# A change to a kernel

A Trainium2 kernel in raw Bass. Each change is traced through the code before it is run; then its result is given, and at the end why.

## The inputs

From the reference program:

~~~python
D_MODEL = 1024
BATCH = 1
SEQ = 1024
DEPTH = 1
EPS = 1e-6
A_WIDTH = 768
A_GROUPS = 4
A_GROUP_DIM = A_WIDTH // A_GROUPS
CHUNK = 128
B_PATTERNS = ((128, 1), (512, 4), (2048, 16))
B_GROUPS = len(B_PATTERNS)
B_HEADS_PER_GROUP = 4
B_HEADS = B_GROUPS * B_HEADS_PER_GROUP
B_HEAD_DIM = 64
B_QKV_WIDTH = B_HEADS * B_HEAD_DIM
B_OUT_WIDTH = B_HEADS_PER_GROUP * B_HEAD_DIM
BLOCK = 128
MEM_LEN = 256
M_HEADS = 4
M_HEAD_DIM = 128
M_WIDTH = M_HEADS * M_HEAD_DIM
N_BRANCHES = 3
REL_BUCKETS = 32
REL_MAX_DISTANCE = 2048
IN_SIZES = (A_WIDTH, A_WIDTH, A_WIDTH,
            B_QKV_WIDTH, B_QKV_WIDTH, B_QKV_WIDTH, B_OUT_WIDTH,
            M_WIDTH, M_WIDTH,
            N_BRANCHES * D_MODEL)
IN_TOTAL = sum(IN_SIZES)
_first_inputs = first_inputs
_narrow_inputs = first_inputs
SSM_GROUP = 16
SSM_GROUPS = D_MODEL // 64
SSM_WIDTH = SSM_GROUPS * SSM_GROUP
SSM_STATE = 64
DIFF_HEADS = D_MODEL // 256
DIFF_HEAD_DIM = 64
SWA_Q_HEADS = D_MODEL // 256
WINDOW = 128
def setup_inputs(seed=0):
    out = dict(first_inputs(seed))
    for name, value in second_inputs(seed + 1).items():
        if name != "x":
            out[name + "_2"] = value
    return out
def setup_inputs(seed=0):
    import zlib
    import numpy as np
    out = dict(_drawn_inputs(seed))
    spreads = {}
    factors = {'norm_gain_2': 4.228,
     'ssm_lam_re_2': 64.0,
     'ssm_lam_im_2': 13.908,
     'ssm_log_step_2': 4.008,
     'ssm_b_re_2': 3.707,
     'ssm_b_im_2': 34.595,
     'ssm_c_re_2': 3.7,
     'ssm_c_im_2': 30.508,
     'ssm_d_2': 3.159,
     'glu_w_2': 3.814,
     'glu_b_2': 8.0,
     'diff_subln_2': 8.0,
     'swa_sinks_2': 64.0}
    for name, (base, spread) in spreads.items():
        noise = np.random.default_rng([zlib.crc32(name.encode()), seed]).standard_normal(out[name].shape)
        drawn = base * np.exp(spread * noise) if base else spread * noise
        out[name] = __import__('jax').numpy.asarray(drawn.astype(out[name].dtype))
    for name, factor in factors.items():
        out[name] = (out[name] * factor).astype(out[name].dtype)
    return out
~~~

## The kernel

This version passes the check below. Parts that the changes do not touch are left out, as marked.

~~~python
import math
from contextlib import ExitStack
import numpy as np
import concourse.bass as bass
from concourse import mybir
ALU = mybir.AluOpType
ACT = mybir.ActivationFunctionType
AX_X = mybir.AxisListType.X
F32 = mybir.dt.float32
I32 = mybir.dt.int32
F32R = mybir.dt.float32r
P = 128
D = 1024
S = 1024
KT = D // P
TT = S // P
# ... lines 17 to 19 left out
MEM = 256
# ... lines 21 to 27 left out
        self.nc, self.stack = nc, stack
        self.psum = stack.enter_context(nc.psum_tensor("psum", [P, 8, HALF], F32))
        self.names, self.sems = 0, []
    def sb(self, stack, name, shape, dt=F32):
        self.names += 1
        return stack.enter_context(self.nc.sbuf_tensor(f"{name}_{self.names}", shape, dt))
# ... lines 34 to 41 left out
def bank(core, first, count=2):
    return core.psum[:, first:first + count, :].rearrange("p a b -> p (a b)")
# ... lines 44 to 64 left out
    def __init__(self, core, stack, tiles, double=()):
# ... lines 66 to 179 left out
def stage_norm_transpose(core, tiles, src, gain, shift, dst, ident, eps, from_sbuf=False, ahead=None, room=None):
    nc = core.nc
    with ExitStack() as stack:
# ... lines 183 to 202 left out
        with nc.Block(no_gpsimd_drain=True) as block:
            @block.sync
            def _(sp):
                if from_sbuf:
                    if ahead:
                        ahead.ahead_load(sp)
                    return
                for t in range(tiles):
                    if t >= 2:
                        sp.wait_ge(scaled, t - 1)
                        sp.wait_ge(summed, t - 1)
                    sp.dma_start(rows[t], src[t]).then_inc(x_loaded[t % 2], 16)
                    if ahead and t == 1:
                        ahead.ahead_load(sp)
            def split(act, t):
                act.wait_ge(moved if shift is None else shifted, t + 1)
                act.copy(dst[:, HI, :, t * P:(t + 1) * P], whole[:, t % 2, :, :]).then_inc(high, 1)
            @block.scalar
            def _(act):
                for t in range(tiles):
                    if not from_sbuf:
                        act.wait_ge(x_loaded[t % 2], 16 * (t // 2 + 1))
                    if t >= 1:
                        act.wait_ge(summed, t)
                    act.activation(sq, rows[t], ACT.Square,
                                   accum_out=ssq[:, t:t + 1]).then_inc(summed, 1)
                    act.wait_ge(summed, t + 1)
                    act.activation(std[:, t:t + 1], ssq[:, t:t + 1], ACT.Sqrt,
                                   bias=eps[:, 0:1], scale=1.0 / D).then_inc(rooted, 1)
                    if t >= 2:
                        split(act, t - 2)
                    if ahead and t == 3:
                        ahead.ahead_high(act)
                split(act, tiles - 2)
                split(act, tiles - 1)
            @block.gpsimd
            def _(pool):
                for t in range(tiles):
                    pool.wait_ge(high, t + 1)
                    pool.tensor_tensor(dst[:, LO, :, t * P:(t + 1) * P], whole[:, t % 2, :, :],
                                       dst[:, HI, :, t * P:(t + 1) * P].bitcast(F32), ALU.subtract).then_inc(low, 1)
            def move(dve, t):
                dve.wait_ge(turned, t + 1)
                part = whole[:, t % 2, :, :]
                if t >= 2:
                    dve.wait_ge(high, t - 1)
                    dve.wait_ge(low, t - 1)
                dve.tensor_tensor(part, bank(core, 2 * (t % 2)).rearrange("p (k s) -> p k s", k=KT),
                                  gain.unsqueeze(2).to_broadcast([P, KT, P]), ALU.mult).then_inc(moved, 1)
                if shift is not None:
                    dve.wait_ge(moved, t + 1)
                    dve.tensor_tensor(part, part, shift.unsqueeze(2).to_broadcast([P, KT, P]),
                                      ALU.add).then_inc(shifted, 1)
            @block.vector
            def _(dve):
                for t in range(tiles):
                    dve.wait_ge(rooted, t + 1)
                    dve.reciprocal(rstd[:, t:t + 1], std[:, t:t + 1]).then_inc(inverted, 1)
                    dve.wait_ge(inverted, t + 1)
                    if t >= 2:
                        dve.wait_ge(turned, t - 1)
                    dve.tensor_scalar(xn[:, t % 2, :], rows[t], rstd[:, t:t + 1], None,
                                      ALU.mult).then_inc(scaled, 1)
                    if t >= 1:
                        move(dve, t - 1)
                    if ahead and t == 4:
                        ahead.ahead_low(dve)
                move(dve, tiles - 1)
                dve.wait_ge(low, tiles)
            @block.tensor
            def _(pe):
                for t in range(tiles):
                    pe.wait_ge(scaled, t + 1)
                    if t >= 2:
                        pe.wait_ge(moved, t - 1)
                    for k in range(KT):
                        last = pe.transpose(bank(core, 2 * (t % 2))[:, k * P:(k + 1) * P],
                                            xn[:, t % 2, k * P:(k + 1) * P], ident)
                    last.then_inc(turned, 1)
def stage_heads(core, n, src, tokens, w, same, scale, norm_col, dst, eps, room=None):
# ... lines 283 to 289 stand in the diff
        if room is None:
            room = core.sb(stack, "squares_roots", [P, 2, tokens])
        sq, rs = room[:, 0, :], room[:, 1, :]
        projected = core.sem("projected")
        squared = core.sem("squared")
        summed = core.sem("summed")
        rooted = core.sem("rooted")
        inverted = core.sem("inverted")
        normed = core.sem("normed")
        def dense(u):
            return bank(core, 2 * u)[:, 0:tokens]
        sums = bank(core, 4)[:, 0:tokens]
        with nc.Block(no_gpsimd_drain=True) as block:
            @block.sync
            def _(sp):
                w.fetch(sp)
            @block.tensor
            def _(pe):
                def sum_squares(i, u, second):
                    pe.wait_ge(squared, 2 * i + u)
                    if not second:
                        pe.wait_ge(rooted, 2 * i + (u - 1))
                    for h in halves:
                        last = pe.matmul(sums[:, h], same, sq[:, h], start=True, stop=True)
                    last.then_inc(summed, 1)
                def tile(i, u, first, last):
                    w.ready(pe, i, u)
                    if not first:
                        pe.wait_ge(normed, 2 * i + (u - 1))
                    for m, h in enumerate(halves):
                        for tiles in (range(early), range(early, KT)):
                            done = product(pe, dense(u)[:, h], w.lhs(u), lambda part, k: src[:, part, k, h], tiles)
                            if m == 0 and tiles[0] == 0 and not (first and u == 0):
                                sum_squares(i, u, first)
                    done.then_inc(projected, 1)
                walk(pe, n, tile)
                sum_squares(n // 2, 0, False)
            @block.scalar
            def _(act):
                def tile(i, u, first, last):
                    act.wait_ge(projected, 2 * i + (u + 1))
                    if not (first and u == 0):
                        act.wait_ge(summed, 2 * i + u)
                    act.activation(sq[:, :], dense(u), ACT.Square).then_inc(squared, 1)
                    if not last:
                        w.split_high(act, i + 1, u)
                    act.wait_ge(summed, 2 * i + (u + 1))
                    if not (first and u == 0):
                        act.wait_ge(normed, 2 * i + u)
                    act.activation(rs[:, :], sums, ACT.Sqrt, bias=eps[:, 0:1],
                                   scale=scale).then_inc(rooted, 1)
                w.first_high(act)
                walk(act, n, tile)
            @block.vector
            def _(dve):
                def tile(i, u, first, last):
                    if not last:
                        w.split_low(dve, i + 1, u)
                    dve.wait_ge(rooted, 2 * i + (u + 1))
                    dve.reciprocal(rs[:, :], rs[:, :]).then_inc(inverted, 1)
                    dve.wait_ge(inverted, 2 * i + (u + 1))
                    dve.scalar_tensor_tensor(out=tile_of(dst, 2 * i + u),
                                             in0=dense(u), scalar=norm_col(2 * i + u),
                                             in1=rs[:, :], op0=ALU.mult, op1=ALU.mult).then_inc(normed, 1)
                w.first_low(dve)
                walk(dve, n, tile)
def stage_rows(core, src_units, weights, ncols, ahead=None):
    nc = core.nc
    with ExitStack() as stack:
        w = weights if isinstance(weights, SplitMatrix) else SplitMatrix(core, stack, weights, ncols)
        made = core.sem("rows_made")
        kept = [core.sem("rows_kept_dve"), core.sem("rows_kept_act")]
        with nc.Block(no_gpsimd_drain=True) as block:
            @block.sync
            def _(sp):
                w.fetch(sp)
                if ahead:
                    ahead.ahead_load(sp)
            @block.tensor
            def _(pe):
# ... lines 370 to 396 left out
def feature_weights(core, stack, groups, double=()):
    return SplitTiles(core, stack, [(g.n, g.weights) for g in groups], double)
# ... lines 399 to 413 left out
def stage_features(core, src, groups, w=None, ahead=None, beside=()):
# ... lines 415 to 425 left out
        def between(method, engine, body, after=False):
# ... lines 427 to 543 left out
def stage_attention(core, units, ident, width_max=256):
    nc = core.nc
    n = len(units)
    with ExitStack() as stack:
# ... lines 548 to 551 left out
        total = core.sb(stack, "total", [P, 2, 4])
        inv = core.sb(stack, "inv", [P, 2, 4])
# ... lines 554 to 563 left out
        stored = core.sem("stored")
# ... lines 565 to 572 left out
        with nc.Block(no_gpsimd_drain=True) as block:
            @block.tensor
            def _(pe):
                def scores(u):
                    d = units[u]
# ... lines 578 to 584 left out
                def turn(u):
                    d = units[u]
# ... lines 587 to 596 left out
                def mix(u):
                    d = units[u]
# ... lines 599 to 601 left out
                    if u >= 2:
                        pe.wait_ge(stored, u - 1)
# ... lines 604 to 617 left out
            def _(dve):
                def step(ins):
                    steps[0] += 1
                    ins.then_inc(small, 1)
                    dve.wait_ge(small, steps[0])
                def maxima(u):
                    d = units[u]
# ... lines 625 to 629 left out
                    if d["bias"] is None:
                        step(dve.tensor_reduce(m, S_(u)[:, :, 0:d["width"]], AX_X, ALU.max))
                    else:
# ... lines 633 to 636 left out
                        step(last)
                    if d["sink"] is not None:
                        step(dve.tensor_tensor(m, m, d["sink"], ALU.max))
                        step(dve.tensor_tensor(extra[:, s, :], d["sink"], m, ALU.subtract))
                    dve.tensor_scalar(low[:, s, :], m, -1.0, None, ALU.mult).then_inc(maxed, 1)
                def weights(u):
                    d = units[u]
# ... lines 644 to 647 left out
                    if d["sink"] is not None:
                        step(dve.tensor_tensor(total[:, s, :], total[:, s, :], extra[:, s, :], ALU.add))
                    step(dve.reciprocal(inv[:, s, :], total[:, s, :]))
                    for h in range(4):
                        w = p[:, s, h, 0:d["width"]]
                        last = dve.tensor_scalar(w, w, inv[:, s, h:h + 1], None, ALU.mult)
                    last.then_inc(weighted, 1)
                def move(u):
                    d = units[u]
# ... lines 657 to 661 left out
                def store(u):
                    dve.wait_ge(mixed, u + 1)
                    dst, view = units[u]["store"]
                    if units[u]["keep"]:
                        dve.tensor_copy(dst, view(O_(u))).then_inc(stored, 1)
                    else:
                        dve.tensor_tensor(dst, view(O_(u)), dst, ALU.mult).then_inc(stored, 1)
# ... lines 669 to 678 left out
            def _(act):
                def move(u):
                    d = units[u]
# ... lines 682 to 686 left out
                def exps(u):
                    d = units[u]
                    s = u % 2
                    sums = d["keep"][1] if d["keep"] else total[:, s, :]
# ... lines 691 to 712 left out
def window_units(qkT, v, oT, table, table16, maxima, sums):
    units = []
    for g in range(3):
        for t in range(TT):
# ... lines 717 to 747 left out
            units.append(dict(width=width, q=q, k=k, bias=bias, sink=None, values=values, out=out,
                              store=(dst, view), keep=(maxima[:, at:at + 4], sums[:, at:at + 4])))
    return units
def stage_combine(core, maxima, sums, oT, ybT, ident, sel):
    nc = core.nc
    with ExitStack() as stack:
# ... lines 754 to 767 left out
        with nc.Block(no_gpsimd_drain=True) as block:
# ... lines 769 to 788 left out
            def _(dve):
                done = [0]
                def step(ins):
                    done[0] += 1
                    ins.then_inc(chain, 1)
                    dve.wait_ge(chain, done[0])
# ... lines 795 to 802 left out
                step(dve.tensor_tensor(top[:, :], m[:, 0, :], m[:, 1, :], ALU.max))
                step(dve.tensor_tensor(top[:, :], top[:, :], m[:, 2, :], ALU.max))
# ... lines 805 to 808 left out
                step(dve.tensor_tensor(l, l, m, ALU.mult))
                step(dve.tensor_tensor(top[:, :], l[:, 0, :], l[:, 1, :], ALU.add))
                step(dve.tensor_tensor(top[:, :], top[:, :], l[:, 2, :], ALU.add))
                step(dve.reciprocal(top[:, :], top[:, :]))
# ... lines 813 to 815 left out
                for n in range(6):
# ... lines 817 to 822 left out
                    if g > 0:
                        dve.wait_ge(used, n + 1)
                        step(dve.tensor_tensor(y, y, prod[:, :], ALU.add))
                    if g == 2:
                        step(dve.tensor_tensor(ybT[:, pair, :], ybT[:, pair, :], y, ALU.mult))
# ... lines 828 to 831 left out
def stage_gated_values(core, src, weights, wide_dram, wide, vv, eps):
    nc = core.nc
    width = A_WIDTH // 2
    with ExitStack() as stack:
# ... lines 836 to 849 left out
        with nc.Block(no_gpsimd_drain=True) as block:
# ... lines 851 to 885 left out
            def _(dve):
                steps = [0]
                def step(ins):
                    steps[0] += 1
                    ins.then_inc(chain, 1)
                    dve.wait_ge(chain, steps[0])
                w.split_low(dve)
                for t in range(TT):
# ... lines 894 to 896 left out
                    step(dve.tensor_tensor(mean[:, s:s + 1], part[:, s, 0:1], part[:, s, 1:2], ALU.add))
                    step(dve.tensor_scalar(mean[:, s:s + 1], mean[:, s:s + 1], 1 / A_WIDTH, None, ALU.mult))
                    x = act_v[:, s, :]
                    step(dve.tensor_scalar(x, x, mean[:, s:s + 1], None, ALU.subtract))
# ... lines 901 to 903 left out
                    step(dve.reciprocal(rstd[:, s:s + 1], rstd[:, s:s + 1]))
                    step(dve.scalar_tensor_tensor(out=vv[:, t, :], in0=x, scalar=rstd[:, s:s + 1],
# ... lines 906 to 1047 left out
def stage_output(core, yT, weights, base_tile, gate, dst, final=None):
    nc = core.nc
    with ExitStack() as stack:
# ... lines 1051 to 1059 left out
        if final:
# ... lines 1061 to 1070 left out
            stored = [core.sem("final_stored") for _ in range(2)]
        tokens = lambda t: yT[:, :, t * P:(t + 1) * P]
        with nc.Block(no_gpsimd_drain=True) as block:
            @block.sync
            def _(sp):
# ... lines 1076 to 1081 left out
                if final:
                    sp.dma_start(gain[:, :], final_gain).then_inc(gain_loaded, 16)
                    for t in range(TT):
                        sp.wait_ge(scaled, t + 1)
                        sp.dma_start(out_tiles[t], rows_out[:, t % 2, :]).then_inc(stored[t % 2], 16)
                    for s in stored:
# ... lines 1088 to 1122 left out
            def _(dve):
# ... lines 1124 to 1127 left out
                def scale(t):
                    dve.wait_ge(rooted, t + 1)
                    dve.reciprocal(stat[:, 1, t:t + 1], stat[:, 1, t:t + 1]).then_inc(inverted, 1)
                    dve.wait_ge(inverted, t + 1)
                    if t >= 2:
                        dve.wait_ge(stored[t % 2], 16 * (t // 2))
# ... lines 1134 to 1162 left out
        self.core, self.cond_cols, self.ada, self.ada_b, self.gate_b = core, cond_cols, ada, ada_b, gate_b
# ... lines 1164 to 1228 left out
class SsmMatrices(Beside):
# ... lines 1230 to 1257 left out
    def gpsimd(self, pool):
# ... lines 1259 to 1261 left out
        def step(ins):
            steps[0] += 1
            ins.then_inc(chain, 1)
            pool.wait_ge(chain, steps[0])
        def tt(out, a, b, op):
            step(pool.tensor_tensor(out, a, b, op))
        def ts(out, a, s1, op1, s2=None, op2=ALU.bypass):
            if s2 is None:
                step(pool.tensor_scalar(out, a, s1, None, op1))
            else:
                step(pool.tensor_scalar(out, a, s1, s2, op1, op2))
# ... lines 1273 to 1279 left out
        def exponential(out, x, k, r):
# ... lines 1281 to 1290 left out
            step(pool.tensor_copy(whole[:, :], k))
# ... lines 1292 to 1295 left out
        step(pool.tensor_copy(d_cols[:, :], dd))
# ... lines 1297 to 1320 left out
        step(pool.memset(c, -1.0))
# ... lines 1322 to 1340 left out
        step(pool.tensor_copy(powers[:, 0, 0, :], pre[:, 8, :]))
        step(pool.tensor_copy(powers[:, 1, 0, :], pim[:, 8, :]))
# ... lines 1343 to 1357 left out
        step(pool.memset(G[:, :, P:2 * P], 0.0))
# ... lines 1359 to 1362 left out
        step(pool.tensor_copy(G[:, :, 7 * N:8 * N], B))
# ... lines 1364 to 1483 left out
                        dve.tensor_tensor(later, later,
                                          bank(core, a, 1).rearrange("p (g s) -> p g s", g=4)[:, :, 0:P - 2 ** k],
                                          ALU.add).then_inc(x_new, 1)
def stage_ssm_output(core, Y, scratch_y, glu_dram, glu_b, yT):
    nc = core.nc
    N = SSM_GROUPS
    with ExitStack() as stack:
        ys = core.sb(stack, "ssm_ys", [P, 2, S])
        sig = core.sb(stack, "ssm_sig", [P, 2, S])
        w = core.sb(stack, "glu_w", [P, 2, 2 * P])
        saved = core.sem("y_saved")
        loaded = core.sem("y_loaded")
        mapped = core.sem("y_mapped")
        made = core.sem("glu_made")
        opened = core.sem("glu_opened")
        gated = core.sem("glu_gated")
        with nc.Block(no_gpsimd_drain=True) as block:
            @block.sync
            def _(sp):
                sp.dma_start(w[:, :, :], glu_dram).then_inc(loaded, 16)
                for t in range(8):
                    sp.dma_start(scratch_y[:, :, t, :].rearrange("g h c -> h g c"),
                                 Y[N * t:N * t + N, :, :]).then_inc(saved, 16)
                sp.wait_ge(saved, 128)
                for j in range(2):
                    sp.dma_start(ys[:, j, :], scratch_y[8 * j:8 * j + 8].rearrange("g h t c -> (g h) (t c)"))\
                      .then_inc(loaded, 16)
            @block.scalar
            def _(act):
                act.wait_ge(loaded, 48)
                act.activation(ys[:, :, :], ys[:, :, :], ACT.Gelu_apprx_tanh).then_inc(mapped, 1)
                for m in range(2):
                    act.wait_ge(made, m + 1)
                    act.activation(sig[:, m, :], bank(core, 2 * m), ACT.Sigmoid,
                                   bias=glu_b[:, m:m + 1]).then_inc(opened, 1)
            @block.tensor
            def _(pe):
                pe.wait_ge(mapped, 1)
                for m in range(2):
                    for h in range(2):
                        for k in range(2):
                            last = pe.matmul(bank(core, 2 * m + h, 1), w[:, k, m * P:(m + 1) * P],
                                             ys[:, k, h * HALF:(h + 1) * HALF], start=(k == 0), stop=(k == 1))
                    last.then_inc(made, 1)
            @block.vector
            def _(dve):
                for m in range(2):
                    dve.wait_ge(opened, m + 1)
                    dve.tensor_tensor(sig[:, m, :], ys[:, m, :], sig[:, m, :], ALU.mult).then_inc(gated, 1)
                    dve.wait_ge(gated, m + 1)
                    by_chunk = yT[:, m, :].rearrange("p (c t) -> p c t", t=8)
                    dve.tensor_tensor(by_chunk, by_chunk, sig[:, m, :].rearrange("p (t c) -> p c t", t=8),
                                      ALU.mult)
def stage_diff_tables(core, lam_dram, neg_lam):
    nc = core.nc
    with ExitStack() as stack:
        rows = core.sb(stack, "lam_rows", [P, 4, 64])
        prod = core.sb(stack, "lam_prod", [P, 64])
        dots = core.sb(stack, "lam_dots", [P, 2])
        loaded = core.sem("lam_loaded")
        dotted = core.sem("lam_dotted")
        exped = core.sem("lam_exped")
        with nc.Block(no_gpsimd_drain=True) as block:
            @block.sync
            def _(sp):
                sp.dma_start(rows[:, :, :], lam_dram).then_inc(loaded, 16)
            @block.vector
            def _(dve):
                dve.wait_ge(loaded, 16)
                for i in range(2):
                    dve.tensor_tensor_reduce(prod[:, :], rows[:, 2 * i, :], rows[:, 2 * i + 1, :], 1.0, 0.0,
                                             ALU.mult, ALU.add, dots[:, i:i + 1]).then_inc(dotted, 1)
                    dve.wait_ge(dotted, i + 1)
                dve.wait_ge(exped, 1)
                dve.tensor_tensor(neg_lam[:, :], dots[:, 1:2], dots[:, 0:1], ALU.subtract).then_inc(dotted, 1)
                dve.wait_ge(dotted, 3)
                dve.tensor_scalar(neg_lam[:, :], neg_lam[:, :], -LAM_INIT, None, ALU.add)
            @block.scalar
            def _(act):
                act.wait_ge(dotted, 2)
# ... lines 1564 to 1570 stand in the diff
        bias = core.sb(stack, "alibi", [P, 2, D])
        p = core.sb(stack, "diff_p", [P, 3, 2, D])
        pT = core.sb(stack, "diff_pT", [P, 2, D])
# ... lines 1574 to 1580 stand in the diff
        maxed = core.sem("diff_maxed")
        small = core.sem("diff_small")
        exped = core.sem("diff_exped")
        weighted = core.sem("diff_weighted")
        turned = core.sem("diff_turned")
        moved_act = core.sem("diff_moved_act")
        moved_dve = core.sem("diff_moved_dve")
        mixed = core.sem("diff_mixed")
        stored = core.sem("diff_stored")
        def place(b):
            return HALF * (b % 2) + P * (b // 2)
        with nc.Block(no_gpsimd_drain=True) as block:
            @block.sync
            def _(sp):
                sp.dma_start(far[:, :], far_dram).then_inc(far_loaded, 16)
                for there, into in loads:
                    sp.dma_start(into[:], there).then_inc(loaded, 16)
                sp.wait_ge(loaded, 16 * len(loads))
            @block.tensor
            def _(pe):
                def scores(u):
                    h, t = units[u]
                    width = (t + 1) * P
                    if u >= 1:
                        pe.wait_ge(maxed, u)
                    for c0 in range(0, width, HALF):
                        cw = min(HALF, width - c0)
                        for m in range(2):
                            rows = slice(64 * m, 64 * m + 64)
                            last = pe.matmul(bank(core, 2 * m)[:, c0:c0 + cw], qT[rows, h, t * P:(t + 1) * P],
                                             kT[rows, h, c0:c0 + cw], start=True, stop=True)
                    last.then_inc(scored, 1)
                def turn(u):
                    h, t = units[u]
                    pe.wait_ge(weighted, u + 1)
                    if u >= 1:
                        pe.wait_ge(moved_act, u)
                        pe.wait_ge(moved_dve, u)
                    for b in range(t + 1):
                        last = pe.transpose(bank(core, 4)[:, place(b):place(b) + P],
                                            p[:, u % 3, 0, b * P:(b + 1) * P], ident)
                    last.then_inc(turned, 1)
                def mix(u):
                    h, t = units[u]
                    pe.wait_ge(moved_act, u + 1)
                    pe.wait_ge(moved_dve, u + 1)
                    if u >= 2:
                        pe.wait_ge(stored, u - 1)
                    for b in range(t + 1):
                        last = pe.matmul(bank(core, 6 + u % 2, 1)[:, 0:P], pT[:, u % 2, place(b):place(b) + P],
                                         v[:, b, h * P:(h + 1) * P], start=(b == 0), stop=(b == t))
                    last.then_inc(mixed, 1)
                for u in range(n + 3):
                    if u < n:
                        scores(u)
                    if 2 <= u < n + 2:
                        turn(u - 2)
                    if u >= 3:
                        mix(u - 3)
            @block.vector
            def _(dve):
                steps = [0]
                def step(ins):
                    steps[0] += 1
                    ins.then_inc(small, 1)
                    dve.wait_ge(small, steps[0])
                def slopes(h):
                    step(dve.tensor_scalar(bias[:, h % 2, :], far[:, :], 2.0 ** -(5 + h), None, ALU.mult))
                def maxima(u):
# ... lines 1650 to 1656 stand in the diff
                        dve.wait_ge(turned, u - 2)
                    for m in range(2):
                        last = dve.tensor_tensor_reduce(
                            p[:, u % 3, m, 0:width], bank(core, 2 * m)[:, 0:width], bias[:, h % 2, D - width:D],
                            1.0, -3e38, ALU.add, ALU.max, top[:, s, m:m + 1])
                    step(last)
                    dve.tensor_scalar(low[:, s, :], top[:, s, :], -1.0, None, ALU.mult).then_inc(maxed, 1)
                def weights(u):
                    h, t = units[u]
# ... lines 1666 to 1676 stand in the diff
                    dve.wait_ge(turned, u + 1)
                    if u >= 2:
                        dve.wait_ge(mixed, u - 1)
                    if t == 0:
                        dve.sem_inc(moved_dve, 1)
                        return
                    odd = (t + 1) // 2 * P
                    dve.tensor_copy(pT[:, u % 2, HALF:HALF + odd],
                                    bank(core, 5, 1)[:, 0:odd]).then_inc(moved_dve, 1)
# ... lines 1686 to 1693 stand in the diff
                        weights(u - 1)
                    if u < n:
                        maxima(u)
                    if 2 <= u < n + 2:
                        move(u - 2)
                    if u >= 4:
                        store(u - 4)
            @block.scalar
            def _(act):
                def move(u):
                    h, t = units[u]
                    act.wait_ge(turned, u + 1)
                    if u >= 2:
                        act.wait_ge(mixed, u - 1)
                    even = (t + 2) // 2 * P
                    act.copy(pT[:, u % 2, 0:even], bank(core, 4, 1)[:, 0:even]).then_inc(moved_act, 1)
                def exps(u):
                    h, t = units[u]
                    s = u % 2
                    width = (t + 1) * P
                    act.wait_ge(maxed, u + 1)
                    if u >= 2:
                        act.wait_ge(weighted, u - 1)
                    for m in range(2):
                        last = act.activation(p[:, u % 3, m, 0:width], p[:, u % 3, m, 0:width], ACT.Exp,
                                              bias=low[:, s, m:m + 1], accum_out=total[:, s, m:m + 1])
                    last.then_inc(exped, 1)
                for u in range(n + 2):
                    if u < n:
                        exps(u)
                    if u >= 2:
                        move(u - 2)
def stage_diff_norm(core, o, subln, ident, eps, yT):
    nc = core.nc
    with ExitStack() as stack:
        sq = core.sb(stack, "dn_sq", [P, TT * 512])
        r = core.sb(stack, "dn_r", [P, 4 * TT])
        sub = core.sb(stack, "dn_sub", [P, 1])
        squared = core.sem("dn_squared")
        rooted = core.sem("dn_rooted")
        chain = core.sem("dn_chain")
        scaled = core.sem("dn_scaled")
        turned = core.sem("dn_turned")
        moved = core.sem("dn_moved")
        heads = lambda a: a.rearrange("p (h d) -> p h d", d=P)
        with nc.Block(no_gpsimd_drain=True) as block:
            @block.vector
            def _(dve):
                dve.tensor_scalar(sub[:, :], subln, 1.0 - LAM_INIT, None, ALU.mult).then_inc(chain, 1)
                flat = o.rearrange("p t d -> p (t d)")
                dve.tensor_tensor(sq[:, :], flat, flat, ALU.mult).then_inc(chain, 1)
                dve.wait_ge(chain, 2)
                dve.tensor_reduce(r[:, :], heads(sq[:, :]), AX_X, ALU.add).then_inc(squared, 1)
                dve.wait_ge(rooted, 1)
                dve.reciprocal(r[:, :], r[:, :]).then_inc(chain, 1)
                dve.wait_ge(chain, 3)
                for t in range(TT):
                    dve.tensor_tensor(heads(o[:, t, :]), heads(o[:, t, :]),
                                      r[:, 4 * t:4 * t + 4].unsqueeze(2).to_broadcast([P, 4, P]),
                                      ALU.mult).then_inc(scaled, 1)
                for t in range(TT):
                    dve.wait_ge(turned, t + 1)
                    y = yT[:, 2:6, t * P:(t + 1) * P]
                    dve.scalar_tensor_tensor(out=y, in0=heads(bank(core, t % 4, 1)), scalar=sub[:, 0:1], in1=y,
                                             op0=ALU.mult, op1=ALU.mult).then_inc(moved, 1)
            @block.scalar
            def _(act):
                act.wait_ge(squared, 1)
                act.activation(r[:, :], r[:, :], ACT.Sqrt, bias=eps[:, 0:1], scale=1 / P).then_inc(rooted, 1)
            @block.tensor
            def _(pe):
                for t in range(TT):
                    pe.wait_ge(scaled, t + 1)
                    if t >= 4:
                        pe.wait_ge(moved, t - 3)
                    for h in range(4):
                        last = pe.transpose(bank(core, t % 4, 1)[:, h * P:(h + 1) * P],
                                            o[:, t, h * P:(h + 1) * P], ident)
                    last.then_inc(turned, 1)
def stage_swa_inputs(core, far_dram, table, v, ident):
# ... lines 1774 to 1805 left out
def first_block(core, A, const, cols, x1, later, dbg):
# ... lines 1807 to 1810 left out
    with ExitStack() as out_stack:
        mergedT = core.sb(out_stack, "mergedT", [P, KT, S])
        stack = out_stack.enter_context(ExitStack())
# ... lines 1814 to 1857 left out
        with ExitStack() as m_stack:
# ... lines 1859 to 1871 left out
            units = [dict(width=MEM, q=[mqT[:, h, t * P:(t + 1) * P] for h in range(4)],
# ... lines 1873 to 1877 left out
            stage_attention(core, units, ident)
# ... lines 1879 to 1893 left out
def second_block(core, A, const, cols, x1, later, out, dbg):
# ... lines 1895 to 1899 left out
    with ExitStack() as stack:
# ... lines 1901 to 1910 left out
        with ExitStack() as h_stack:
# ... lines 1912 to 1938 left out
            units = []
            for t in range(TT):
                width = 256 if t else P
                rows = [slice(64 * (n // 2), 64 * (n // 2) + 64) for n in range(4)]
                units.append(dict(
# ... lines 1944 to 1953 left out
            stage_attention(core, units, ident)
# ... lines 1955 to 1961 left out
        with ExitStack() as d_stack:
            neg_lam = core.sb(d_stack, "neg_lam", [P, 1])
            stage_diff_tables(core, A["lam"], neg_lam)
            o = core.sb(d_stack, "diff_o", [P, TT, 512])
            stage_diff_attention(core, qT, kT, v, A["far"], neg_lam[:, 0:1], ident, o,
# ... lines 1967 to 1980 left out
        core = Core(nc, stack)
# ... lines 1982 to 2030 left out
    return np.ascontiguousarray(np.stack(stacks, axis=1))
# ... lines 2032 to 2034 left out
    I = {k: np.asarray(v) for k, v in inputs.items()}
# ... lines 2036 to 2097 left out
~~~

## The check

Each version is built for the chip and then run in the instruction-level simulator with its race detector on. The run must end, and the outputs must be finite and agree with the reference within bounds. A version can fail by a data race, a semaphore race, a deadlock, NaN or inf, wrong values, a read of memory that it has not written, or a refusal by the build. The simulator fills memory that was never written with NaN and refuses most reads of bytes that still belong to an earlier tile.

## Change 1, to the kernel above

~~~diff
--- before.py
+++ after.py
@@ -283,7 +283,7 @@
     nc = core.nc
     width = min(tokens, HALF)
     halves = [slice(h * width, (h + 1) * width) for h in range(tokens // width)]
-    early = 4
+    early = 1
     with ExitStack() as stack:
         if not isinstance(w, SplitTiles):
             w = SplitTiles(core, stack, [(n, w)])
@@ -1564,7 +1564,7 @@
                 act.activation(dots[:, :], dots[:, :], ACT.Exp).then_inc(exped, 1)
 def stage_diff_attention(core, qT, kT, v, far_dram, neg_lam, ident, out, loads):
     nc = core.nc
-    units = [(h, t) for h in range(4) for t in range(TT)]
+    units = [(h, t if h % 2 == 0 else TT - 1 - t) for h in range(4) for t in range(TT)]
     n = len(units)
     with ExitStack() as stack:
         far = core.sb(stack, "far", [P, D])
@@ -1574,7 +1574,7 @@
         top = core.sb(stack, "diff_top", [P, 2, 2])
         low = core.sb(stack, "diff_low", [P, 2, 2])
         total = core.sb(stack, "diff_total", [P, 2, 2])
-        inv = core.sb(stack, "diff_inv", [P, 2, 2])
+        inv = core.sb(stack, "diff_inv", [P, 8, 2])
         far_loaded = core.sem("far_loaded")
         loaded = core.sem("later_inputs_loaded")
         scored = core.sem("diff_scored")
@@ -1650,7 +1650,7 @@
                     h, t = units[u]
                     s = u % 2
                     width = (t + 1) * P
-                    if t == 0:
+                    if u % TT == 0:
                         slopes(h)
                     dve.wait_ge(scored, u + 1)
                     if u >= 3:
@@ -1666,11 +1666,11 @@
                     s = u % 2
                     width = (t + 1) * P
                     dve.wait_ge(exped, u + 1)
-                    step(dve.reciprocal(inv[:, s, :], total[:, s, :]))
-                    step(dve.tensor_scalar(inv[:, s, 1:2], inv[:, s, 1:2], neg_lam, None, ALU.mult))
+                    step(dve.reciprocal(inv[:, u % 8, :], total[:, s, :]))
+                    ratio = inv[:, u % 8, 1:2]
+                    step(dve.tensor_scalar(ratio, ratio, neg_lam, total[:, s, 0:1], ALU.mult, ALU.mult))
                     p1, p2 = p[:, u % 3, 0, 0:width], p[:, u % 3, 1, 0:width]
-                    step(dve.tensor_scalar(p2, p2, inv[:, s, 1:2], None, ALU.mult))
-                    dve.scalar_tensor_tensor(out=p1, in0=p1, scalar=inv[:, s, 0:1], in1=p2, op0=ALU.mult,
+                    dve.scalar_tensor_tensor(out=p1, in0=p2, scalar=ratio, in1=p1, op0=ALU.mult,
                                              op1=ALU.add).then_inc(weighted, 1)
                 def move(u):
                     h, t = units[u]
@@ -1686,8 +1686,8 @@
                 def store(u):
                     h, t = units[u]
                     dve.wait_ge(mixed, u + 1)
-                    dve.tensor_copy(out[:, t, h * P:(h + 1) * P], bank(core, 6 + u % 2, 1)[:, 0:P])\
-                       .then_inc(stored, 1)
+                    dve.tensor_scalar(out[:, t, h * P:(h + 1) * P], bank(core, 6 + u % 2, 1)[:, 0:P],
+                                      inv[:, u % 8, 0:1], None, ALU.mult).then_inc(stored, 1)
                 dve.wait_ge(far_loaded, 16)
                 for u in range(n + 4):
                     if 1 <= u <= n:
~~~

### Trace

1. The hunks, in order.
- `early = 4` becomes `early = 1` in `stage_heads`. It moves the cut in each projection tile (dense banks 0-3) at which `sum_squares` (banks 4-5) is issued. Semaphores near it: squared, rooted, summed.
- `units` in `stage_diff_attention`: odd heads now walk t from 7 down to 0. It touches widths, the `t == 0` branch and the columns of `out`.
- `inv` grows from [P, 2, 2] to [P, 8, 2].
- The `slopes(h)` guard becomes `u % TT == 0`; this touches the `bias` slots.
- `weights`: the reciprocal goes to slot u % 8, ratio takes two pointer scalars, the scaling of p2 is dropped, and p1 = p2 * ratio + p1.
- `store`: the copy becomes a multiply by `inv[:, u % 8, 0:1]`, from bank 6 or 7.

2. `early`. The tile ranges become range(1) and range(1, 8), so k = 0 and then k = 1..7: every k once, in order. The call `sum_squares` fires when `m == 0 and tiles[0] == 0`, once per tile after the first, as before. Does it hit an open accumulation group? The open group is in `bank(core, 2 * u)`, banks 0-3, and sums is `bank(core, 4)`. The Trainium skill (PSUM page) says that first_mm clears bits only in the bank that it writes, so the dense group survives. The body of `product` is left out; the printed call passes only the range, and k = 0 still lies in the first range.

3. Can the earlier `sum_squares` deadlock? It waits for squared 2i + u, which ACT raises for the previous tile after that tile's projected. That increment hangs on `done`, issued by PE one tile earlier. Its rooted wait is 2i + u - 1, the tile before that, which needs a summed already issued. For tile 2 (i=1, u=0): squared 2 needs projected 2, summed 1 and `split_high` for the earlier slot. `w.ready` stands before the call in both versions, so it adds no new edge. The ACT wait for summed 2 is met by this call. The wait only falls earlier in the same tile, and nothing on the other engines waits for k = 1..3 alone. No cycle.

4. Units by number: u=7 is (0,7), u=8 is (1,7), u=15 is (1,0), u=16 is (2,0), u=23 is (2,7), u=24 is (3,7), u=31 is (3,0). All 32 pairs appear once, so every block of `out` is stored. Each engine reads h, t from the same list.

5. Bias. At u = 0, 8, 16, 24 `slopes(h)` writes bias[:, h % 2] through `step`, before the first maxima of that head. At u=8, h=1, t=7 it is written before the 1024-wide read. Slot 0 is rewritten at u=16; its last reader is maxima(7), closed by its own `step(last)`. The width slice `D - width:D` depends only on t. Closed.

6. Score banks. For t=7, c0 = 0 and 512, m=0 writes banks 0-1 and m=1 banks 2-3. scores(8) waits for maxed 8, raised after maxima(7) waited for its reduces. Falling widths leave stale columns, but maxima, exps, weights and turn all use the same t and read 0:(t+1)*P only. Closed.

7. The `t == 0` path in the DVE move. `dve.sem_inc(moved_dve, 1)` is not tied to a datapath instruction, and the skill (PSUM page) warns that a sequencer increment can fire before earlier engine work completes. Could the increment of u=15 overtake the copy of u=14? Before it stands `dve.wait_ge(turned, u + 1)`, i.e. turned 16. PE raises that in turn(15), which first waits `pe.wait_ge(moved_dve, u)`, 15. The fifteenth increment is the copy of u=14. So that copy is complete before the increment. For u=16, turned 17 needs moved_dve 16, the increment of u=15. For u=31, turned 32 needs moved_dve 31, the copy of u=30. Values 15, 16, 17 arrive in order. No ambiguous wait.

8. Bank 5 and pT around the two t=0 units. turn(15) and turn(16) write only place(0) = 0 in bank 4, and mix reads pT columns 0:128, filled by ACT with even = 128. turn(17) writes place(1) = 512 in bank 5 after moved_dve 17; the last reader, move(14), ended by step 7. move(17) writes pT half 1 after mixed 16, and mix(15) follows all earlier mixes on PE. At u=8, t=7, odd = 512 fills 512:1024, which is what mix(8) reads. Closed.

9. p slots. maxima(u) writes p[u % 3] after turned u - 2, i.e. turn(u-3). For u=3 this is turn(0), which waited for weighted 1, so the read of p2 and the write of p1 in weights(0) are also done. exps(u) waits for maxed u + 1. The dropped in-place scaling of p2 removes a `step` with its own increment and wait; `steps[0]` counts in `step` itself, so the counts stay matched. The new reader of p2 is the fused instruction, fed by ACT under exped u + 1. Nothing else reads the scaled p2.

10. total. The second instruction reads `total[:, s, 0:1]` as well. exps(u+2) overwrites slot s only after weighted u + 1, raised by the fused instruction after both steps. ratio is written under `step`, so its use as a pointer scalar is not stale. Both pointer scalars are F32 [P, 1], meeting the one-dtype rule of the VectorE scalar page. All inputs start at partition 0.

11. Arithmetic. ratio = (1/s2) * neg_lam * s1. p1 becomes p1 + p2 * neg_lam * s1 / s2. Then mix multiplies by v, and store multiplies by 1/s1: p1 v / s1 + neg_lam p2 v / s2. The old result is the same. Row scaling commutes with the product because query rows are the partitions of bank 6 + u % 2 and of inv. Is the range safe? Each p is at most 1 with maximum 1, so s1 and s2 lie between 1 and about 1024; ratio stays finite and fp32 relative rounding is kept.

12. inv lifetime. In trip u DVE runs weights(u-1), maxima(u), move(u-2), store(u-4). At trip 12 weights(11) writes slot 3, then store(8) reads slot 0, written in trip 9. Slot 0 is rewritten by weights(16) in trip 17. Its last reader, store(8), ran in trip 12. Is it complete? mix(10) waits for stored 9, store(10) in trip 14 waits for mixed 11, so store(8) had finished before trip 17. For the last, store(31) in trip 35 reads slot 7, written by weights(31) in trip 32 under `step`. With the old two slots weights would have overrun it; eight suffice.

13. store reads PSUM as its only tensor input, with an SBUF pointer scalar, and writes F32 to SBUF; this is legal for VectorE. It waits for mixed u + 1, and mix(u+2) waits for stored u + 1 before reusing the bank. The tail still has n + 4 trips and ends at store(31). inv grows by 48 bytes per partition, which is small.

14. Weighing. No fault follows from the printed lines. The riskiest new access is the late read of inv in store, closed by the waits for stored 9 and mixed 11 in step 12 and the `step` on the reciprocal; next is the untied increment at u=15, 16 and 31, closed by turned depending on moved_dve. The residual risk is the unseen body of `product`. The forecast is a pass.

Verdict before the run: it passes the check (chance of passing: 93 in 100).

### Result

The version passed the check.

## Why change 1 passed

A near version failed with a data race:

~~~text
RaceCondition: Single-core race (core 0)
WRITE(diff_inv_339) without proper synchronization with prior op READ(diff_inv_339) which is DVE instruction #988, but this WRITE is only synchronized with DVE instructions through #986.
Prior Instruction I-12259 : DVE TensorScalarPtr wait:S[diff_mixed_350]>=1 out=[dt.float32@diff_o_331_set:[[4096, 128], [1, 128]]] in=[dt.float32@psum_set+3072:[[4096, 128], [1, 128]], dt.float32@diff_inv_339_set:[[8, 128], [1, 1]]] op0=AluOpType.mult reverse0=False op1=AluOpType.bypass reverse1=False apply_transpose=False is_tensor_scalar_addr=False is_scalar_tensor_tensor=False is_tensor_tensor_scan=False negate_second_output=False  update:S[diff_stored_351]++1
[cut]
~~~

From that version to this one:

~~~diff
--- before.py
+++ after.py
@@ -1575,5 +1575,5 @@
         low = core.sb(stack, "diff_low", [P, 2, 2])
         total = core.sb(stack, "diff_total", [P, 2, 2])
-        inv = core.sb(stack, "diff_inv", [P, 4, 2])
+        inv = core.sb(stack, "diff_inv", [P, 8, 2])
         far_loaded = core.sem("far_loaded")
         loaded = core.sem("later_inputs_loaded")
@@ -1667,6 +1667,6 @@
                     width = (t + 1) * P
                     dve.wait_ge(exped, u + 1)
-                    step(dve.reciprocal(inv[:, u % 4, :], total[:, s, :]))
-                    ratio = inv[:, u % 4, 1:2]
+                    step(dve.reciprocal(inv[:, u % 8, :], total[:, s, :]))
+                    ratio = inv[:, u % 8, 1:2]
                     step(dve.tensor_scalar(ratio, ratio, neg_lam, total[:, s, 0:1], ALU.mult, ALU.mult))
                     p1, p2 = p[:, u % 3, 0, 0:width], p[:, u % 3, 1, 0:width]
@@ -1688,5 +1688,5 @@
                     dve.wait_ge(mixed, u + 1)
                     dve.tensor_scalar(out[:, t, h * P:(h + 1) * P], bank(core, 6 + u % 2, 1)[:, 0:P],
-                                      inv[:, u % 4, 0:1], None, ALU.mult).then_inc(stored, 1)
+                                      inv[:, u % 8, 0:1], None, ALU.mult).then_inc(stored, 1)
                 dve.wait_ge(far_loaded, 16)
                 for u in range(n + 4):
~~~

The riskiest place is the late read of `inv` in `store`. In trip u, DVE runs `weights(u - 1)`, `maxima(u)`, `move(u - 2)` and `store(u - 4)`.

With `u % 4`, `store(0)` reads slot 0 as the last instruction of trip 4. `weights(4)` opens trip 5 and rewrites slot 0. Its only wait is `dve.wait_ge(exped, u + 1)`, which goes back to `maxima(4)`, issued before that store. The message fits: the prior read is the TensorScalarPtr on `diff_inv` that waited for `diff_mixed` at 1, so `store(0)`, #988. The write is synchronized only through #986, likely the `maxed` instruction of `maxima(4)`. The message does not name the write; likely it is the reciprocal of `weights(4)`.

With `inv[:, u % 8, :]`, slot 0 is rewritten by `weights(8)` in trip 9. `mix(2)` waits for `stored` 1 through `pe.wait_ge(stored, u - 1)`, and `store(2)` in trip 6 waits for `mixed` 3. The read is therefore complete before trip 9.

The deciding rule fits the message: on VectorE, the rewrite of a slot that an earlier instruction read, as here, needs a wait or an explicit drain that covers the earlier read. The skill's VectorE page measures same-engine read-after-write only. It does not settle this write-after-read on a chip, and it is not run there.

The trace in hindsight. The forecast was right. Step 12 decided it: slot 0 is written in trip 9, read by `store(8)` in trip 12 and rewritten in trip 17, with `stored` 9 and `mixed` 11 ordering the read before the rewrite. Those numbers recount correctly. It shows that two slots fail and eight suffice. It did not test four, where slot distance alone is enough for the values but no wait covers the read.



Steps 2 and 3 rested in part on left-out code, the body of `product`, `walk` and `w.ready`. The pass settles the doubt about `product` and the forecast's order of `sum_squares` for the simulator. It also settles the untied increment of step 7 there only.

To carry over. When a change moves the read of a rotating buffer to a later pipeline stage on the same engine, find the wait that covers the last read before the slot is rewritten; a slot count that keeps program order right can still leave that read unsynchronized.
